# A change to a kernel

A Trainium2 kernel in raw Bass. Each change is traced through the code before it is run; then its result is given, and at the end why.

## The inputs

From the reference program:

~~~python
D_MODEL = 1024
BATCH = 1
SEQ = 2048
DEPTH = 1
DEC_BATCH = 8
DEC_SEQ = 16
PAST_LEN = 1024
CHUNK = 64
D_MIX = D_MODEL
D_A = D_MIX // 2
A_GROUPS = 4
A_GROUP_DIM = D_A // A_GROUPS
GMLP_CHUNK = 128
D_B = D_MIX - D_A
B_HEADS = 8
B_HEAD_DIM = D_B // B_HEADS
CONV_WIDTH = 4
LRU_C = 8.0
N_GROUPS = 4
EXPERTS_PER_GROUP = 8
N_EXPERTS = N_GROUPS * EXPERTS_PER_GROUP
TOP_K_INNER = 2
D_EXPERT = D_MODEL // 2
MOE_BLOCK = 128
EPS = 1e-6
kernel_name = "hymba_gmlp_rglru_hier_moe_stream_step"
~~~

The reference program's inputs, by name, type and shape:

~~~text
x_prompt: float32 [1, 2048, 1024]
x_sample: float32 [8, 16, 1024]
state_conv: float32 [1, 8, 3, 512]
state_rglru: float32 [1, 8, 512]
norm1_g: float32 [1, 1024]
w_in: float32 [1, 1024, 2048]
gmlp_ln_g: float32 [1, 512]
gmlp_ln_b: float32 [1, 512]
gmlp_w_s: float32 [1, 4, 128, 128]
gmlp_b_s: float32 [1, 4, 128]
conv_w: float32 [1, 4, 512]
conv_b: float32 [1, 512]
lru_w_a: float32 [1, 8, 64, 64]
lru_b_a: float32 [1, 8, 64]
lru_w_x: float32 [1, 8, 64, 64]
lru_b_x: float32 [1, 8, 64]
lru_lambda: float32 [1, 512]
w_out: float32 [1, 1024, 1024]
norm2_g: float32 [1, 1024]
router_group_w: float32 [1, 1024, 4]
router_group_b: float32 [1, 4]
router_expert_w: float32 [1, 1024, 32]
router_expert_b: float32 [1, 32]
expert_w_gate: float32 [1, 32, 1024, 512]
expert_w_up: float32 [1, 32, 1024, 512]
expert_w_down: float32 [1, 32, 512, 1024]
final_norm_g: float32 [1024]
~~~

## The kernel

This version passes the check below. Parts that the changes do not touch are left out, as marked.

~~~python
from contextlib import ExitStack
import concourse.bass as bass
from concourse import mybir
ALU = mybir.AluOpType
ACT = mybir.ActivationFunctionType
AX = mybir.AxisListType
F32 = mybir.dt.float32
U32 = mybir.dt.uint32
I32 = mybir.dt.int32
BF16 = mybir.dt.bfloat16
P = 128
D = 1024
KD = D // P
DA = 512
NC = DA // P
GT = 2
G = GT * P
SEQ = 2048
NPG = SEQ // G
STREAMS, FRAMES = 8, 16
NTOK = SEQ + STREAMS * FRAMES
NTILE = NTOK // P
TAPS = 4
NG, EPG = 4, 8
NE = NG * EPG
DE = 512
KE = DE // P
SIZES = (180, 156, 140, 132, 128)
CH = SIZES[0]
R1 = CH - P
RT = 64
CPE = -(-NTOK // CH)
SLOTS = CPE * CH
TMIN = 66
NW = NE + 1
EPS = 1e-6
GELU_C = 0.7978845608028654
BANKS = 8
BANK = 512
N_PAD = 96
RG = 4
LH = P // 2
DW = D + 16
FAR = 65536
class PsumJobs:
    def __init__(self, segments, begins):
        self.first, self.per, self.where = {}, {}, {}
# ... lines 48 to 59 left out
    def bank(self, seg, job):
        return self.where[seg, job][0]
    def before(self, seg, it, job):
        b, u = self.where[seg, job]
        return it * self.per[seg][b] + (self.first[seg][b] + u)
def group_jobs(tiles, prev, ahead, plain=False):
    jobs = []
    for t in range(2):
        jobs += [f"xb{t}"] + ([f"lp{t - 1}"] if 0 < t <= prev else [])
        jobs += [f"h2T{t}a", f"h2T{t}b"] if t < prev else []
    jobs += (["lg0"] if prev else []) + ["v0"] + (["lp1"] if prev > 1 else [])
    jobs += [f"v{t}" for t in range(1, tiles)] + (["lg1"] if prev > 1 else [])
    jobs += [f"ga{c}" for c in range(NC)] + ["gg0", "gg1"] + (["pf"] if prev else [])
    jobs += [f"s{t}" for t in range(tiles)] + ["u0", "u1"]
    jobs += [f"xT{j}" for j in range(4)] if ahead else []
    return jobs + (["p2", "p4", "p1", "p5", "p6", "p3", "p7@p2"] if not plain
                   else [f"o{t}{h}" for t in range(tiles) for h in range(2)])
PAIRS = range(KD // 2)
JOBS = PsumJobs([
# ... lines 79 to 87 left out
], {"chunk": 1})
def squares(g, what, t):
    if what == "in":
        if isinstance(g, int) and g == 0:
            return t
        return (g - 1) * 2 * GT + GT + t
    if isinstance(g, int) and g >= NPG - 1:
        return (NPG - 1) * 2 * GT + GT + 1 + (g - NPG + 1) * GT + t
    return g * 2 * GT + 2 * GT + t
def hymba_step(nc, a):
    with ExitStack() as ctx:
        def sb(name, shape, dt=F32):
            return ctx.enter_context(nc.sbuf_tensor(name, shape, dt))
        def sem(name):
            return ctx.enter_context(nc.semaphore(name))
        acc = nc.dram_tensor("acc_rows", [NTOK, DW], F32).ap()
        mixed = nc.dram_tensor("w_mixed", [3, P, 4 * BANK], F32).ap()
        h2_rows = nc.dram_tensor("h2_rows", [NTOK, D], F32).ap()
        table = nc.dram_tensor("slot_table", [NE * SLOTS + CH, 2], U32).ap()
# ... lines 107 to 112 left out
        xa, xr = rows_m[:, 0], rows_m[:, 1]
# ... lines 114 to 141 left out
        before = sb("before", [P, P], BF16)
# ... lines 143 to 227 left out
        ps = [ctx.enter_context(nc.psum_tensor(f"ps{b}", [P, BANK], F32)) for b in range(BANKS)]
# ... lines 229 to 250 left out
        xa_loaded = [sem(f"xa_loaded{t}") for t in range(GT)]
# ... lines 252 to 288 left out
        ix_loaded = sem("ix_loaded")
        xg_loaded = sem("xg_loaded")
        sg_ready = sem("sg_ready")
        nx_loaded = sem("nx_loaded")
# ... lines 293 to 312 left out
        def wait(eng, s, value):
            if not (isinstance(value, int) and value <= 0):
                eng.wait_ge(s, value)
        def wait_full(eng, seg, it, job):
            eng.wait_ge(psum_full[JOBS.bank(seg, job)], JOBS.before(seg, it, job) + 1)
            return ps[JOBS.bank(seg, job)]
        def wait_free(eng, seg, it, job):
            wait(eng, psum_read[JOBS.bank(seg, job)], JOBS.before(seg, it, job))
            return ps[JOBS.bank(seg, job)]
        def wait_out(eng, seg, it, job):
            eng.wait_ge(psum_read[JOBS.bank(seg, job)], JOBS.before(seg, it, job) + 1)
        def full(seg, job):
            return psum_full[JOBS.bank(seg, job)]
        def read(seg, job):
            return psum_read[JOBS.bank(seg, job)]
        pads = iter(range(N_PAD))
        def carry(eng):
            n = next(pads)
            return eng.tensor_tensor(pad[:, n:n + 1], mhalf[:, 0:1], mhalf[:, 0:1], ALU.mult)
        N_CONST = 12
        def size_ends(eng):
            return [0] + [eng.value_load(plan[0:1, 2 * P + k:2 * P + k + 1], min_val=2 * k + 4, max_val=P - 2)
                          for k in range(len(SIZES))]
        def rest_width(size):
            return RT // 2 if size - P <= RT // 2 else RT
        block = ctx.enter_context(nc.Block())
        @block.sync
        def _(sp):
            def load_x(g, t, dst, s):
                sp.dma_start(dst[:, t], a["x"].rearrange("(n p) d -> n p d", p=P)[bass.ds(g * GT + t, 1)]
                             .rearrange("a p d -> p (a d)")).then_inc(s[t], 16)
            for t in range(GT):
                load_x(0, t, xa, xa_loaded)
            sp.dma_start(g1row, a["norm1_g"]).then_inc(g1row_loaded, 16)
            win = a["w_in"].rearrange("(k p) n -> p k n", p=P)
            def load_w(lo, n, s):
                sp.dma_start(w_in_v[:, :, lo:lo + n], win[:, :, lo:lo + n]).then_inc(s, 16)
# ... lines 350 to 387 left out
            for t in range(GT):
                load_x(1, t, xa, xa_loaded)
            sp.wait_ge(const_pool, 5)
            tv = table[0:NE * SLOTS].rearrange("(q p n) c -> q p (n c)", p=NE * CPE // 4, n=CH)
# ... lines 392 to 398 left out
            def quarter(i, j):
                return a["w_out"].rearrange("(k p) n -> p k n", p=P)[:, 4 * i:4 * i + 4, j * BANK:(j + 1) * BANK]
            def load_q(s, src):
                sp.dma_start(w_q[s], src).then_inc(wo_loaded[s], 16)
            def load_mixed(s, i):
                sp.dma_start(w_flat[s], mixed[i]).then_inc(wo_loaded[s], 16)
            for s, (i, j) in ((3, (0, 0)), (2, (0, 1)), (1, (1, 0)), (0, (1, 1))):
                load_q(s, quarter(i, j))
            def keep_mixed():
                sp.wait_ge(mix_ready, 2)
                sp.dma_start(mixed[1], w_flat[2]).then_inc(wo_loaded[2], 16)
                sp.wait_ge(mix_ready, 4)
                sp.dma_start(mixed[0], w_flat[0]).then_inc(wo_loaded[0], 16)
                sp.dma_start(mixed[2], w_flat[1]).then_inc(wo_loaded[1], 16)
                sp.wait_ge(wo_loaded[2], 32)
                load_q(2, quarter(0, 0))
                sp.wait_ge(wo_loaded[0], 32)
                load_q(0, quarter(1, 0))
            def rows(dst, g, t):
                n = g * GT + t
                return dst[0:NTOK].rearrange("(n p) d -> n p d", p=P)[bass.ds(n, 1)].rearrange("a p d -> p (a d)")
            def group(seg, it, g, nxt, tiles):
                for t in range(nxt):
                    if t == 0:
                        wait_full(sp, seg, it, "xT3")
                    load_x(g + 2, t, xa, xa_loaded)
                def store_x1(t, job):
                    wait_out(sp, seg, it, job)
                    sp.dma_start(rows(acc, g, t)[:, 0:D], xr[:, t]).then_inc(acc_stored[t], 16)
                if seg in ("loop", "final"):
                    wait_full(sp, seg, it, "p2")
                    load_mixed(0, 0)
                    wait_full(sp, seg, it, "p4")
                    load_q(1, quarter(1, 1))
                    wait_full(sp, seg, it, "p1")
                    load_mixed(2, 1)
                    if seg == "final":
                        wait_full(sp, seg, it, "p5")
                        load_q(3, quarter(0, 1))
                    wait_full(sp, seg, it, "p6")
                    load_q(0, quarter(1, 0))
                    if seg != "final":
                        wait_full(sp, seg, it, "p3")
                        load_mixed(1, 2)
                    store_x1(0, "p3")
                    wait_full(sp, seg, it, "p7")
                    load_q(2, quarter(0, 0))
                    store_x1(1, "p7")
                else:
                    for t in range(tiles):
                        store_x1(t, f"o{t}1")
                for t in range(tiles):
                    sp.wait_ge(h2_ready[t], g + 1)
                    sp.dma_start(rows(h2_rows, g, t), h2[:, t]).then_inc(h2_stored[t], 16)
            def next_xr(seg, it, g, tiles):
                for t in range(tiles):
                    sp.wait_ge(h2_stored[t], 16 * g)
                    sp.wait_ge(acc_stored[t], 16 * g)
                    load_x(g, t, xr, xr_loaded)
            group("first", 0, 0, GT, GT)
            sp.dma_start(g2c[:], a["norm2_g"].rearrange("a (k p) -> p k a", p=P), allow_slow_non_contiguous=True).then_inc(g2c_loaded, 16)
            keep_mixed()
# ... lines 461 to 468 left out
            sp.dma_start(a["conv_p"], xbT[:, :, 0:TAPS - 1]).then_inc(state_out, 16)
            sp.wait_ge(h_ready, NPG)
            sp.dma_start(a["h_p"], hlast[:]).then_inc(state_out, 16)
            next_xr("last", 0, NPG, 1)
            sp.wait_ge(vn_ready, GT * NPG + 1)
            sp.dma_start(a["v_s"], vn[:, 0]).then_inc(state_out, 16)
            wait_out(sp, "last", 0, "xb1")
            for c in range(NC):
                sp.dma_start(a["conv_s"][:, c], xbs[:, c, :, FRAMES:FRAMES + TAPS - 1]).then_inc(state_out, 16)
            sp.wait_ge(h_ready, NPG + 1)
            sp.dma_start(a["h_s"], h0s[:]).then_inc(state_out, 16)
            wait_full(sp, "last", 0, "u1")
            def gate_up(e, i):
                for dst, src in ((wg_e[i], a["w_gate"]), (wu_e[i], a["w_up"])):
                    sp.dma_start(dst, src.rearrange("e (k p) f -> e p k f", p=P)[bass.ds(e, 1)]
                                 .rearrange("a p k f -> p (a k) f")).then_inc(w_loaded[i][0], 16)
            def down(e, i):
                sp.dma_start(wd_e[i], a["w_down"].rearrange("e (f p) d -> e p f d", p=P)[bass.ds(e, 1)]
                             .rearrange("a p f d -> p (a f) d")).then_inc(w_loaded[i][1], 16)
            gate_up(0, 0)
            group("last", 0, NPG, 0, 1)
            down(0, 0)
            sp.wait_ge(xn_ready, GT * NPG + 1)
            sp.dma_start(g1b[:], a["final_g"].broadcast_to([P, D])).then_inc(fg_loaded, 16)
            sp.wait_ge(acc_stored[0], 16 * (NPG + 1))
            sp.wait_ge(h2_stored[0], 16 * (NPG + 1))
            wait_out(sp, "early", 0, "plan")
            chunks = sp.value_load(plan[0:1, 2 * P + len(SIZES) - 1:2 * P + len(SIZES)], min_val=2 * len(SIZES) + 2, max_val=P - 2)
            def expert(q):
                return sp.value_load(plan[0:1, bass.ds(q, 1)], min_val=0, max_val=NE - 1)
            e = expert(1)
            gate_up(e, 1)
            down(e, 1)
            e = expert(2)
            wait_full(sp, "early", 0, "lgu")
            gate_up(e, 0)
            wait_full(sp, "early", 0, "rs")
            down(e, 0)
            e = expert(3)
            wait_full(sp, "chunk", 1, f"gu{KE - 1}")
            gate_up(e, 1)
            wait_full(sp, "chunk", 1, "rs")
            down(e, 1)
            with sp.Fori(4, chunks, 2) as q:
                for i in range(2):
                    e = expert(q + i)
                    wait_full(sp, "chunk", q + i - 2, f"gu{KE - 1}")
                    gate_up(e, i)
                    wait_full(sp, "chunk", q + i - 2, "rs")
                    down(e, i)
            sp.wait_ge(state_out, 16 * (NC + 4))
            for t in range(GT):
                n = NPG + (t == 0)
                sp.wait_ge(acc_stored[t], 16 * n)
                sp.wait_ge(h2_stored[t], 16 * n)
        @block.gpsimd
        def _(pool):
            def made(ins, s=const_pool):
                ins.then_inc(s, 1)
# ... lines 528 to 549 left out
            def root(col, n):
                pool.wait_ge(sq_ready, n + 1)
                carry(pool)
                nc.gpsimd.tensor_scalar(rstd[:, col:col + 1], ssq[:, col:col + 1], 1.0 / D, EPS, ALU.mult,
                                        ALU.add).then_inc(rs_link, 1)
                pool.wait_ge(rs_link, n + 1)
                nc.gpsimd.tensor_tensor(rstd[:, col:col + 1], rstd[:, col:col + 1], mhalf[:, 0:1],
                                        ALU.pow).then_inc(rs_ready, 1)
# ... lines 558 to 566 left out
            for t in range(GT):
                root(t, squares(0, "in", t))
            pool.wait_ge(const_dma, 16 * N_CONST)
            pool.wait_ge(wsTs_loaded, 16 * STREAMS)
# ... lines 571 to 574 left out
            def scatter(n, t):
                pool.wait_ge(slot_ready, n + 1)
                carry(pool)
                for k in range(2):
                    pool.indirect_dma_start(table, bass.IndirectOffsetOnAxis(ap=slot[:, t, k:k + 1], axis=0),
                                            pay[:, t, k, :], None).then_inc(scattered, 16)
            def mix():
                wait_full(pool, "first", 0, "o11")
                nc.gpsimd.tensor_tensor(w_flat[3], w_flat[2], w_flat[3], ALU.subtract).then_inc(mix_ready, 1)
                nc.gpsimd.tensor_tensor(w_flat[2], w_flat[0], w_flat[2], ALU.subtract).then_inc(mix_ready, 1)
                pool.wait_ge(mix_ready, 1)
                nc.gpsimd.tensor_tensor(w_flat[0], w_flat[0], w_flat[3], ALU.subtract).then_inc(mix_ready, 1)
                pool.wait_ge(mix_ready, 3)
                nc.gpsimd.tensor_tensor(w_flat[1], w_flat[1], w_flat[0], ALU.subtract).then_inc(mix_ready, 1)
            def gather(h, tokens=NTOK):
                n = half_rows[h]
                pool.indirect_dma_start(xg[0:n, h, :], None, h2_rows[0:tokens],
                                        bass.IndirectOffsetOnAxis(ap=idx_in[0:n, h, 0:1], axis=0),
                                        bounds_check=tokens - 1, oob_is_err=False).then_inc(xg_loaded, 16)
            def early_index():
                pool.wait_ge(scattered, 16 * 2 * GT * NPG)
                pool.dma_start(idx_in[:, 0, :], table[0:P]).then_inc(ix_loaded, 16)
            def early_rows():
                for t in range(GT):
                    pool.wait_ge(h2_stored[t], 16 * NPG)
                pool.wait_ge(q_ready, NPG + 1)
                pool.wait_ge(ix_loaded, 16)
                gather(0, SEQ)
            def group(g, tiles, prev, ahead):
                for t in range(tiles):
                    pool.wait_ge(var_ready, g * GT + t + 1)
                    carry(pool)
                    nc.gpsimd.tensor_scalar(vrs[:, t], vmv[:, t, :, 1], EPS, None, ALU.add).then_inc(vrs_link, 1)
                    pool.wait_ge(vrs_link, g * GT + t + 1)
                    nc.gpsimd.tensor_tensor(vrs[:, t], vrs[:, t], mhalf[:], ALU.pow).then_inc(vrs_ready, 1)
                for t in range(ahead):
                    root(t, squares(g + 1, "in", t))
                for t in range(prev):
                    scatter((g - 1) * GT + t, t)
                if ahead == 0:
                    early_index()
                for t in range(tiles):
                    root(GT + t, squares(g, "x1", t))
                if ahead == 0:
                    early_rows()
                if prev:
                    pool.wait_ge(scattered, 16 * 2 * GT * g)
                    pool.nop().then_inc(pay_free, 1)
# ... lines 623 to 631 left out
            def load_index_at(row, dst, s):
                pool.dma_start(dst[:, 0, :], table[bass.ds(row, P)]).then_inc(s, 16)
                pool.dma_start(dst[0:R1, 1, :], table[P:][bass.ds(row, R1)]).then_inc(s, 16)
            pool.dma_start(idx_in[0:R1, 1, :], table[P:CH]).then_inc(ix_loaded, 16)
            load_index_at(0, idx_nx, nx_loaded)
            for t in range(GT):
                pool.wait_ge(h2_stored[t], 16 * (NPG + (t == 0)))
                pool.wait_ge(acc_stored[t], 16 * (NPG + (t == 0)))
            wait_full(pool, "last", 0, "o01")
            pool.wait_ge(ix_loaded, 32)
            gather(1)
            wait_out(pool, "early", 0, "plan")
            chunks = pool.value_load(plan[0:1, 2 * P + len(SIZES) - 1:2 * P + len(SIZES)], min_val=2 * len(SIZES) + 2, max_val=P - 2)
            final_q = pool.value_load(plan[0:1, 2 * P + len(SIZES):2 * P + len(SIZES) + 1], min_val=2 * len(SIZES) + 1, max_val=P - 3)
            def load_index(q, dst, s):
                row = pool.value_load(plan[0:1, bass.ds(q + P, 1)], min_val=0, max_val=NE * SLOTS)
                load_index_at(row, dst, s)
            def carried(n):
                pool.wait_ge(moe_carry, n)
                carry(pool).then_inc(moe_carry, 1)
            def gather_rows():
                for h in range(2):
                    gather(h)
            pool.wait_ge(xg_loaded, 32)
            load_index(1, idx_in, ix_loaded)
            pool.wait_ge(ix_loaded, 64)
            wait_full(pool, "early", 0, "p3")
            wait_full(pool, "early", 0, "l1")
            gather_rows()
            load_index_at(0, idx_y, y_stored)
            pool.nop().then_inc(yrs_ready, 1)
            pool.nop().then_inc(moe_carry, 5)
            def fetch_rows():
                for h, n in enumerate(half_rows):
                    pool.indirect_dma_start(part[0:n, h, :], None, acc,
                                            bass.IndirectOffsetOnAxis(ap=idx_out[0:n, h, 0:1], axis=0),
                                            bounds_check=NTOK - 1, oob_is_err=False).then_inc(part_loaded, 16)
            def roots(n):
                pool.wait_ge(ysq_ready, 2 * n + 3)
                carried(7 * n + 3)
                nc.gpsimd.tensor_scalar(rstd[:, 0:2], ssq[:, 0:2], 1.0 / D, EPS, ALU.mult,
                                        ALU.add).then_inc(yms_ready, 1)
                pool.wait_ge(yms_ready, n)
                nc.gpsimd.tensor_tensor(rstd[:, 0:2], rstd[:, 0:2], mhalf[:, 0:2], ALU.pow).then_inc(yrs_ready, 1)
            def store_rows(n, c):
                pool.wait_ge(iy_ready, n)
                pool.wait_ge(yfin_ready, 2 * n)
                carried(c)
                for h, r in enumerate(half_rows):
                    pool.indirect_dma_start(a["y"], bass.IndirectOffsetOnAxis(ap=idx_y[0:r, h, 0:1], axis=0),
                                            yfin[h], None,
                                            bounds_check=NTOK - 1, oob_is_err=False).then_inc(y_stored, 16)
            def row_numbers(n):
                nc.gpsimd.tensor_copy(tok2[:, :, 0:1], idx_out[:, :, 0:1]).then_inc(tok_link, 1)
                pool.wait_ge(tok_link, n + 1)
                nc.gpsimd.tensor_tensor(tok2[:, :, 1:2], tok2[:, :, 0:1], far[:], ALU.add).then_inc(tok_ready, 1)
            def next_rows(q, c):
                pool.wait_ge(nx_loaded, 32 * q + 32)
                carried(c)
                nc.gpsimd.tensor_copy(idx_out[:], idx_nx[:]).then_inc(io_ready, 1)
                pool.wait_ge(io_ready, q + 1)
                carried(c + 1)
                fetch_rows()
                row_numbers(q)
            def more_rows(q, seg, c):
                pool.wait_ge(ix_loaded, 32 * q + 96)
                wait_full(pool, seg, q, "xT3")
                carried(c)
                gather_rows()
                load_index(q + 1, idx_nx, nx_loaded)
            def finish(q, more):
# ... lines 703 to 709 left out
                if more:
                    pool.wait_ge(xg_loaded, 32 * q + 64)
                    load_index(q + 2, idx_in, ix_loaded)
                roots(q)
                pool.wait_ge(part_stored, 32 * q)
# ... lines 715 to 720 left out
            pool.wait_ge(marks_ready, 3)
            pool.wait_ge(xg_loaded, 64)
            load_index(2, idx_in, ix_loaded)
            next_rows(0, 5)
            more_rows(0, "early", 7)
# ... lines 726 to 731 left out
            store_rows(chunks, 7 * chunks + 4)
            pool.wait_ge(xg_loaded, 32 * chunks + 32)
            pool.wait_ge(nx_loaded, 32 * chunks)
            pool.wait_ge(part_stored, 32 * final_q)
            pool.wait_ge(y_stored, 32 * chunks + 32)
        @block.tensor
        def _(pe):
            def inputs(seg, it, tiles, have):
                n = tiles * P
                pe.wait_ge(xn_ready, have)
                for j in range(4):
                    bank = wait_free(pe, seg, it, f"xT{j}")
                    for kk in range(2):
                        for t in range(tiles):
                            mm = pe.transpose(bank[:, kk * n + t * P:kk * n + (t + 1) * P],
                                              xa[:, t, (2 * j + kk) * P:(2 * j + kk + 1) * P], ident[:])
                    mm.then_inc(full(seg, f"xT{j}"), 1)
            def group(seg, it, g, tiles, prev, ahead):
                n = tiles * P
                def channels(kind, lo, p):
                    bank = wait_free(pe, seg, it, f"{kind}{p}")
                    for cc in range(2):
                        col = lo + (2 * p + cc) * P
                        for k in range(KD):
                            mm = pe.matmul(bank[:, cc * n:(cc + 1) * n], w_in_v[:, k, col:col + P], hT[:, k, 0:n],
                                           start=(k == 0), stop=(k == KD - 1))
                    mm.then_inc(full(seg, f"{kind}{p}"), 1)
                def first_use(s, count):
                    if seg == "first":
                        pe.wait_ge(s, count)
                first_use(xb_loaded, 16)
# ... lines 763 to 774 left out
                for t in range(tiles):
                    bank = wait_free(pe, seg, it, f"v{t}")
                    for k in range(KD):
                        if t == 1 and prev > 1 and k == 0:
                            halves(seg, it, 1)
                        if t == 1 and prev > 1 and k == 4:
                            fold_halves(seg, it, 1)
                        mm = pe.matmul(bank[:, :], hT[:, k, t * P:(t + 1) * P], w_in_v[:, k, DA:2 * DA],
                                       start=(k == 0), stop=(k == KD - 1))
                    mm.then_inc(full(seg, f"v{t}"), 1)
                if prev > 1 and tiles == 1:
                    halves(seg, it, 1)
                first_use(const_dma, 16 * N_CONST)
                for p in range(2):
                    banks = [wait_free(pe, seg, it, f"ga{2 * p + h}") for h in range(2)]
                    for cc in range(2):
                        c = 2 * p + cc
                        pe.wait_ge(xc_ready, NC * g + c + 1)
                        for h in range(2):
# ... lines 794 to 796 left out
                            if cc:
                                mm.then_inc(full(seg, f"ga{2 * p + h}"), 1)
                    if prev > 1 and tiles == 1 and p == 0:
                        fold_halves(seg, it, 1)
                first_use(w1_loaded[3], 16)
# ... lines 802 to 815 left out
                for p in range(2):
                    channels("u", 0, p)
                if ahead:
                    inputs(seg, it, ahead, (g + 1) * GT + ahead)
                if seg in ("loop", "final"):
                    products(seg, it, g)
                else:
                    where, counts = (((3, 2), (1, 0)), (1, 1, 1, 1)) if seg == "first" else \
                        (((2, 3), (0, 1)), (2 * NPG + 1, 2 * NPG - 1, 2 * NPG + 1, 2))
                    wait_out(pe, seg, it, "u1")
                    for x, count in enumerate(counts):
                        pe.wait_ge(wo_loaded[x], 16 * count)
                    for t in range(tiles):
                        for i in range(2):
                            if i:
                                pe.wait_ge(cat_ready, g + 1)
                            for h in range(2):
                                bank = wait_free(pe, seg, it, f"o{t}{h}")
                                for k in range(4):
                                    mm = pe.matmul(bank[:, :], catT[:, 4 * i + k, t * P:(t + 1) * P],
                                                   w_q[where[i][h]][:, k, :], start=(i == 0 and k == 0),
                                                   stop=(i == 1 and k == 3))
                                if i:
                                    mm.then_inc(full(seg, f"o{t}{h}"), 1)
                if ahead:
                    wait_out(pe, seg, it, "xT3")
            def products(seg, it, g):
                def product(job, lhs, s):
                    bank = wait_free(pe, seg, it, job)
                    for k in range(4):
                        mm = pe.matmul(bank[:, :], lhs[:, k, :], w_q[s][:, k, :], start=(k == 0), stop=(k == 3))
                    mm.then_inc(full(seg, job), 1)
# ... lines 848 to 880 left out
            def halves(seg, it, t):
                bank = wait_free(pe, seg, it, f"lp{t}")
                wait_out(pe, seg, it, f"h2T{t}b")
                for k in range(0, KD, 2):
                    for h in range(2):
                        mm = pe.matmul(bank[h * LH:(h + 1) * LH, 0:P], rw[:, k + h, :], h2T[:, k + h, :],
                                       start=(k == 0), stop=(k == KD - 2))
                mm.then_inc(full(seg, f"lp{t}"), 1)
            def fold_halves(seg, it, t):
                bank = wait_free(pe, seg, it, f"lg{t}")
                wait_out(pe, seg, it, f"lp{t}")
                pe.matmul(bank[:, 0:NG + NE], lgT[:], fold[:], start=True, stop=True).then_inc(full(seg, f"lg{t}"), 1)
            def logits(seg, it, t):
                bank = wait_free(pe, seg, it, f"lg{t}")
                wait_out(pe, seg, it, f"h2T{t}b")
                if seg == "tail":
                    pe.wait_ge(rwg_ready, 1)
                for k in range(KD):
                    mm = pe.matmul(bank[:, 0:NG + NE], h2T[:, k, :], rw[:, k, 0:NG + NE], start=(k == 0), stop=(k == KD - 1))
                mm.then_inc(full(seg, f"lg{t}"), 1)
            def count_places(seg, it, tiles, gp):
                bank = wait_free(pe, seg, it, "pf")
                n = tiles * NE
                pe.wait_ge(hot_ready, gp * GT + tiles)
                pe.matmul(bank[:, 0:n], before[:], picked[:, 0:tiles, :], start=True, stop=True)
                mm = pe.matmul(bank[:, n:2 * n], each[:], picked[:, 0:tiles, :], start=True, stop=True)
                mm.then_inc(full(seg, "pf"), 1)
            def keep_awake(n):
                for _ in range(n):
                    pe.matmul(ps[BANKS - 1][:, 0:P], ones[:, 0:P], ones[:, 0:P], start=True, stop=True)
# ... lines 911 to 920 left out
            wait_out(pe, "start", 0, "xT3")
            group("first", 0, 0, GT, 0, GT)
            pe.wait_ge(const_dve, 3)
            pe.wait_ge(fold_ready, 2)
            with pe.Fori(1, NPG - 1) as g:
                group("loop", g - 1, g, GT, GT, GT)
            group("final", 0, NPG - 1, GT, GT, 1)
            group("last", 0, NPG, 1, GT, 0)
            turn("tail", 0, 0, NPG)
            logits("tail", 0, 0)
            def columns(seg, q, n, size):
                pe.wait_ge(xg_loaded, 32 * n + 32)
                for j in PAIRS:
                    bank = wait_free(pe, seg, q, f"xT{j}")
                    for k in range(2):
                        for h, n in enumerate((P, TMIN) if size > P else (P,)):
                            at = k * (BANK // 2) + h * P
                            mm = pe.transpose(bank[:, at:at + n], xg[0:n, h, (2 * j + k) * P:(2 * j + k + 1) * P],
                                              ident[0:n, 0:n])
                    mm.then_inc(full(seg, f"xT{j}"), 1)
            def plan_rows():
                bank = wait_free(pe, "early", 0, "plan")
                pe.wait_ge(diag_ready, 1)
                for i in range(2):
                    mm = pe.matmul(bank[:, i * P:(i + 1) * P], ones[:, 0:P], diag[:, i, :], start=True, stop=True)
                mm.then_inc(full("early", "plan"), 1)
            def gate_up(seg, q, i, f, size, between=None):
                bank = wait_free(pe, seg, q, f"gu{f}")
                for m, w in enumerate((wg_e[i], wu_e[i])):
                    if m and between:
                        between()
                    for k in range(KD):
                        mm = pe.matmul(bank[:, m * CH:m * CH + size], w[:, k, f * P:(f + 1) * P],
                                       xTm[:, k, 0:size],
                                       start=(k == 0), stop=(k == KD - 1))
                mm.then_inc(full(seg, f"gu{f}"), 1)
            def rest_rows(seg, q, i, size):
                bank = wait_free(pe, seg, q, "rs")
                w = rest_width(size)
                n = D * w // P
                for f in range(KE):
                    for x in range(P // w):
                        mm = pe.matmul(bank[x * w:(x + 1) * w, 0:n], hTm[:, f, P:P + w], wd_e[i][:, f, x * n:(x + 1) * n],
                                       start=(f == 0), stop=(f == KE - 1))
                mm.then_inc(full(seg, "rs"), 1)
            def early_chunk():
                count_places("tail", 0, 1, NPG)
                pe.wait_ge(xg_loaded, 16)
                for j in PAIRS:
                    bank = wait_free(pe, "early", 0, f"p{j}")
                    for k in range(2):
                        mm = pe.transpose(bank[:, k * P:(k + 1) * P], xg[:, 0, (2 * j + k) * P:(2 * j + k + 1) * P], ident[:])
                    mm.then_inc(full("early", f"p{j}"), 1)
                pe.wait_ge(w_loaded[0][0], 32)
                wait_out(pe, "early", 0, "p3")
                for f in range(KE - 1):
                    gate_up("early", 0, 0, f, P)
                gate_up("early", 0, 0, KE - 1, P, plan_rows)
                wait_out(pe, "early", 0, f"gu{KE - 1}")
                pe.wait_ge(w_loaded[0][1], 16)
                for x in range(2):
                    rows = wait_free(pe, "early", 0, f"m{x}")
                    for f in range(KE):
                        mm = pe.matmul(rows[:, :], hTm[:, f, 0:P], wd_e[0][:, f, x * BANK:(x + 1) * BANK],
                                       start=(f == 0), stop=(f == KE - 1))
                    mm.then_inc(full("early", f"m{x}"), 1)
                pe.wait_ge(xg_loaded, 32)
                for j in range(2):
                    bank = wait_free(pe, "early", 0, f"l{j}")
                    for k in range(4):
                        kk = 4 * j + k
                        mm = pe.transpose(bank[:, k * TMIN:(k + 1) * TMIN], xg[0:TMIN, 1, kk * P:(kk + 1) * P],
                                          ident[0:TMIN, 0:TMIN])
                    mm.then_inc(full("early", f"l{j}"), 1)
                bank = wait_free(pe, "early", 0, "lgu")
                wait_out(pe, "early", 0, "l0")
                wait_out(pe, "early", 0, "l1")
                for k in range(KD):
                    for m, w in enumerate((wg_e[0], wu_e[0])):
# ... lines 1000 to 1014 left out
            def chunk(q, i, size):
                pe.wait_ge(w_loaded[i][0], 16 * (q - i) + 32)
                for f in range(KE):
                    gate_up("chunk", q, i, f, size)
                columns("chunk", q, q + 1, size)
                wait_out(pe, "chunk", q, f"gu{KE - 1}")
                pe.wait_ge(w_loaded[i][1], 8 * (q - i) + 16)
                def token_rows(job, lo, n):
                    bank = wait_free(pe, "chunk", q, job)
                    for f in range(KE):
                        mm = pe.matmul(bank[:, 0:n], hTm[:, f, 0:P], wd_e[i][:, f, lo:lo + n],
                                       start=(f == 0), stop=(f == KE - 1))
                    mm.then_inc(full("chunk", job), 1)
# ... lines 1028 to 1041 left out
        def _(act):
            def h2_columns(seg, it, t, gp, sq_n):
                if seg != "tail":
                    act.wait_ge(sq_ready, sq_n)
                for i, half in enumerate("ab"):
                    bank = wait_full(act, seg, it, f"h2T{t}{half}")
                    nc.scalar.copy(h2T[:, 4 * i:4 * i + 4, :], bank[:, :].rearrange("p (k n) -> p k n", k=4))\
                        .then_inc(read(seg, f"h2T{t}{half}"), 1)
            def halves(seg, it, t):
                bank = wait_full(act, seg, it, f"lp{t}")
                nc.scalar.copy(lgT[:], bank[:, 0:P]).then_inc(read(seg, f"lp{t}"), 1)
            def router_exp(t, gp):
                act.wait_ge(dv_ready, gp * GT + t + 1)
                nc.scalar.activation(dv[:, t, 0:NG + 1], dv[:, t, 0:NG + 1], ACT.Exp).then_inc(dve_exp, 1)
            def square(src, col, n, junk=h2T[:].rearrange("p a b -> p (a b)")):
                wait(act, sq_ready, n)
                nc.scalar.activation(junk, src, ACT.Square,
                                     accum_out=ssq[:, col:col + 1]).then_inc(sq_ready, 1)
            def input_columns(seg, it, tiles):
                n = tiles * P
                for j in range(4):
                    bank = wait_full(act, seg, it, f"xT{j}")
                    nc.scalar.copy(hT[:, 2 * j:2 * j + 2, 0:n], bank[:, 0:2 * n].rearrange("p (k n) -> p k n", k=2))\
                        .then_inc(read(seg, f"xT{j}"), 1)
            def group(seg, it, g, tiles, prev, ahead):
                n = tiles * P
                act.wait_ge(halo_ready, g + 1)
                for p in range(2):
                    if 0 < p <= prev:
                        h2_columns(seg, it, p - 1, g - 1, squares(g - 1, "x1", prev - 1) + 1)
                    bank = wait_full(act, seg, it, f"xb{p}")
                    if seg == "last":
                        for cc in range(2):
                            ins = nc.scalar.copy(xbs[:, 2 * p + cc, :, TAPS - 1:],
                                                 bank[:, cc * n:(cc + 1) * n].rearrange("p (s f) -> p s f", f=FRAMES))
                    else:
                        ins = nc.scalar.copy(xbT[:, 2 * p:2 * p + 2, TAPS - 1:],
                                             bank[:, 0:2 * n].rearrange("p (c n) -> p c n", c=2))
                    ins.then_inc(read(seg, f"xb{p}"), 1)
                if prev > 0:
                    halves(seg, it, 0)
                if prev > 1:
                    h2_columns(seg, it, 1, g - 1, squares(g - 1, "x1", prev - 1) + 1)
                    halves(seg, it, 1)
                for t in range(ahead):
                    act.wait_ge(xa_loaded[t], 16 * g + 32)
                    square(xa[:, t], t, squares(g + 1, "in", t))
                for j in range(NC):
                    bank = wait_full(act, seg, it, f"ga{j}")
                    h = j % 2
                    r = slice(LH * h, LH * (h + 1))
                    for cc in range(2):
                        c = j - h + cc
                        for m in range(2):
                            ins = nc.scalar.activation(ri[r, m, c, 0:n], bank[LH * m:LH * (m + 1), cc * n:(cc + 1) * n],
                                                       ACT.Sigmoid, bias=nb[r, m, c:c + 1])
                    ins.then_inc(read(seg, f"ga{j}"), 1)
                if seg == "first":
                    act.wait_ge(table_ready, 16 * 6)
                    act.wait_ge(const_dve, 8)
                wait_out(act, seg, it, f"ga{NC - 1}")
                for c in range(NC):
                    nc.scalar.activation(aT[:, c, 0:n], ri[:, 0, c, 0:n], ACT.Exp, scale=nsp[:, c:c + 1])
                    nc.scalar.activation(ri[:, 0, c, 0:n], ri[:, 0, c, 0:n], ACT.Tanh, scale=nsp[:, c:c + 1])\
                        .then_inc(at_ready, 1)
                for t in range(prev):
                    router_exp(t, g - 1)
                for p in range(2):
                    if p:
                        act.wait_ge(q_ready, g + 1)
                        nc.scalar.activation(qT[:, :, 0:n], qT[:, :, 0:n], ACT.Sqrt, scale=-1.0).then_inc(gain_ready, 1)
                    bank = wait_full(act, seg, it, f"gg{p}")
                    v = bank[:, 0:2 * n].rearrange("p (c n) -> p c n", c=2)
                    nc.scalar.copy(gS[:, 2 * p:2 * p + 2, 0:n], v)
                    nc.scalar.activation(gt[:, 2 * p:2 * p + 2, 0:n], v, ACT.Square)\
                        .then_inc(read(seg, f"gg{p}"), 1)
                act.wait_ge(gin_ready, g + 1)
                nc.scalar.activation(gt[:, :, 0:n], gt[:, :, 0:n], ACT.Tanh, scale=GELU_C).then_inc(gth_ready, 1)
                if ahead:
                    input_columns(seg, it, ahead)
                if seg == "last":
                    return
                for t in range(tiles):
                    wait_out(act, seg, it, ("p3", "p7")[t] if seg in ("loop", "final") else f"o{t}1")
                    square(xr[:, t], GT + t, squares(g, "x1", t))
            for t in range(GT):
                act.wait_ge(xa_loaded[t], 16)
                square(xa[:, t], t, squares(0, "in", t))
            input_columns("start", 0, GT)
            act.wait_ge(conv_loaded, 16 * 6)
# ... lines 1132 to 1137 left out
            nc.scalar.activation(lamt[:, 2], lamt[:, 1], ACT.Ln, bias=ones[:, 0:1]).then_inc(act_link, 1)
            group("first", 0, 0, GT, 0, GT)
            with act.Fori(1, NPG - 1) as g:
                group("loop", g - 1, g, GT, GT, GT)
            group("final", 0, NPG - 1, GT, GT, 1)
            group("last", 0, NPG, 1, GT, 0)
            act.wait_ge(sq_ready, squares(NPG, "x1", 0))
            h2_columns("tail", 0, 0, NPG, 0)
            wait_out(act, "last", 0, "o01")
            wait_full(act, "last", 0, "u1")
            square(xr[:, 0], GT, squares(NPG, "x1", 0), hT.rearrange("p k n -> p (k n)")[:, 0:D])
            def x_columns(seg, q, size):
                for j in PAIRS:
                    bank = wait_full(act, seg, q, f"xT{j}")
                    nc.scalar.copy(xTm[:, 2 * j:2 * j + 2, 0:size], bank[:, :].rearrange("p (x n) -> p x n", x=2)[:, :, 0:size])\
                        .then_inc(read(seg, f"xT{j}"), 1)
            def row_squares(n):
                for h, r in enumerate(half_rows):
                    act.wait_ge(added, 2 * n + 1 + h)
                    act.wait_ge(ysq_ready, 2 * n + 1 + h)
                    act.wait_ge(yrs_ready, n)
                    nc.scalar.activation(junk[0:r], ysb[0:r, h, 0:D], ACT.Square, accum_out=ssq[0:r, h:h + 1])\
                        .then_inc(ysq_ready, 1)
            def chunk(q, size):
                for f in range(KE):
                    if f == KE - 1:
                        row_squares(q)
                    bank = wait_full(act, "chunk", q, f"gu{f}")
                    nc.scalar.activation(sg[:, f, 0:size], bank[:, 0:size], ACT.Silu).then_inc(sg_ready, 1)
                x_columns("chunk", q, size)
                act.wait_ge(part_stored, 32 * q)
                act.wait_ge(yfin_ready, 2 * q)
                for x in range(2):
                    token_rows("chunk", q, x, BANK // 2 if x and size == P else BANK)
            def token_rows(seg, q, x, n):
                bank = wait_full(act, seg, q, f"m{x}")
                nc.scalar.copy(ysb[:, 0, x * BANK:x * BANK + n], bank[:, 0:n]).then_inc(read(seg, f"m{x}"), 1)
# ... lines 1175 to 1203 left out
        def _(dve):
            V = nc.vector
            def linked(s):
                state = [0, 0]
                def start(base):
                    state[0], state[1] = base, 0
                def link(ins):
                    state[1] += 1
                    ins.then_inc(s, 1)
                    dve.wait_ge(s, state[0] + state[1])
                return start, link, state
# ... lines 1215 to 1218 left out
            def input_rows(g, tiles):
                for t in range(tiles):
                    dve.wait_ge(rs_ready, squares(g, "in", t) + 1)
                    V.scalar_tensor_tensor(out=xa[:, t], in0=xa[:, t], scalar=rstd[:, t:t + 1], in1=g1b[:],
                                           op0=ALU.mult, op1=ALU.mult).then_inc(xn_ready, 1)
            V.memset(ones[:], 1.0).then_inc(const_dve, 1)
# ... lines 1225 to 1232 left out
            for t in range(GT):
                dve.wait_ge(rs_ready, squares(0, "in", t) + 1)
                for h in range(2):
                    bank = wait_full(dve, "start", 0, f"gb{h}")
                    x = xa[:, t, h * BANK:(h + 1) * BANK]
                    ins = V.scalar_tensor_tensor(out=x, in0=x, scalar=rstd[:, t:t + 1], in1=bank[:, :],
                                                 op0=ALU.mult, op1=ALU.mult)
# ... lines 1240 to 1250 left out
            MAIN, CHOOSE, ASSIGN = 22, 13, 9
            def group(seg, it, g, tiles, prev, ahead):
                n = tiles * P
                start_m(g * MAIN)
# ... lines 1255 to 1272 left out
                if prev > 0:
                    choose(seg, it, 0, g - 1)
                if seg == "first":
                    dve.wait_ge(const_dma, 16 * N_CONST)
                for t in range(tiles):
# ... lines 1278 to 1289 left out
                    ins.then_inc(read(seg, f"v{t}"), 1)
                    if t == 0 and prev > 1:
                        choose(seg, it, 1, g - 1)
                    wait_out(dve, seg, it, f"v{t}")
                    link(V.tensor_tensor(vn[:, t], vn[:, t], lngb[:], ALU.mult))
                    V.tensor_tensor(vn[:, t], vn[:, t], lnbb[:], ALU.add).then_inc(vn_ready, 1)
                wait_out(dve, seg, it, f"ga{NC - 1}")
                if seg == "first":
                    dve.wait_ge(table_ready, 16 * 6)
                iv, rv, av, qv = ri[:, 1, :, 0:n], ri[:, 0, :, 0:n], aT[:, :, 0:n], qT[:, :, 0:n]
# ... lines 1300 to 1337 left out
                def mixer_a():
                    for p in range(2):
                        bank = wait_full(dve, seg, it, f"u{p}")
                        V.tensor_tensor(catT[:, 2 * p:2 * p + 2, 0:n], bank[:, 0:2 * n].rearrange("p (c n) -> p c n", c=2),
                                        sS[:, 2 * p:2 * p + 2, 0:n], ALU.mult).then_inc(read(seg, f"u{p}"), 1)
# ... lines 1343 to 1386 left out
                def add(job, t, h):
                    bank = wait_full(dve, seg, it, job)
                    x = xr[:, t, h * BANK:(h + 1) * BANK]
                    return V.tensor_tensor(x, bank[:, :], x, ALU.add)
# ... lines 1391 to 1418 left out
                for t in range(tiles):
                    dve.wait_ge(rs_ready, squares(g, "x1", t) + 1)
                    V.scalar_tensor_tensor(out=h2[:, t], in0=xr[:, t], scalar=rstd[:, GT + t:GT + t + 1], in1=g2b[:],
                                           op0=ALU.mult, op1=ALU.mult).then_inc(h2_ready[t], 1)
# ... lines 1423 to 1459 left out
            def take_places(seg, it, tiles):
                bank = wait_full(dve, seg, it, "pf")
                V.tensor_copy(places[:, 0:64 * tiles], bank[:, 0:64 * tiles]).then_inc(read(seg, "pf"), 1)
# ... lines 1463 to 1499 left out
            def gated(seg, q, f, size):
                bank = ps[JOBS.bank(seg, f"gu{f}")]
                dve.wait_ge(sg_ready, KE * q + f + 1)
                V.tensor_tensor(hTm[:, f, 0:size], bank[:, CH:CH + size], sg[:, f, 0:size], ALU.mult)\
                    .then_inc(read(seg, f"gu{f}"), 1)
# ... lines 1505 to 1560 left out
            V.tensor_copy(plan[0:1, 0:2 * P], bank[0:1, 0:2 * P]).then_inc(read("early", "plan"), 1)
# ... lines 1562 to 1577 left out
            def norm_rows(n):
                dve.wait_ge(y_stored, 32 * n)
                dve.wait_ge(oy_ready, n)
                V.tensor_copy(idx_y[:, :, 0:1], offy[:]).then_inc(iy_ready, 1)
                dve.wait_ge(yrs_ready, n + 1)
                for h, r in enumerate(half_rows):
                    V.scalar_tensor_tensor(out=yfin[h], in0=ysb[0:r, h, 0:D], scalar=rstd[0:r, h:h + 1],
                                           in1=g1b[0:r], op0=ALU.mult, op1=ALU.mult).then_inc(yfin_ready, 1)
# ... lines 1586 to 1599 left out
            def rest_rows(seg, q, size):
                bank = wait_full(dve, seg, q, "rs")
                w = rest_width(size)
                n = D * w // P
                for x in range(P // w):
                    ins = V.tensor_copy(ysb[0:size - P, 1, x * n:(x + 1) * n], bank[x * w:x * w + size - P, 0:n])
                ins.then_inc(read(seg, "rs"), 1)
            def early_chunk():
                bank = wait_full(dve, "early", 0, "lgu")
                dve.wait_ge(sgl_ready, 1)
                V.tensor_tensor(hrow[0:RT], bank[RT:, :], sgl, ALU.mult).then_inc(read("early", "lgu"), 1)
                bank = wait_full(dve, "early", 0, "lh")
                V.tensor_copy(hTm[:, :, P:CH], bank[:, 0:KE * TMIN].rearrange("p (f n) -> p f n", f=KE)[:, :, 0:R1])\
                    .then_inc(read("early", "lh"), 1)
                rest_rows("early", 0, CH)
                wait_out(dve, "early", 0, "rs")
# ... lines 1616 to 1626 left out
def kernel(**inputs):
# ... lines 1628 to 1652 left out
    aps = {n: nc.dram_tensor(f"in_{n}", v.shape, F32, kind="ExternalInput").ap() for n, v in arrays.items()}
    aps |= {n: nc.dram_tensor(f"out_{n}", v, F32, kind="ExternalOutput").ap() for n, v in outs.items()}
# ... lines 1655 to 1663 left out
~~~

## The check

Each version is built for the chip and then run in the instruction-level simulator with its race detector on. The run must end, and the outputs must be finite and agree with the reference within bounds. A version can fail by a data race, a semaphore race, a deadlock, NaN or inf, wrong values, a read of memory that it has not written, or a refusal by the build. The simulator fills memory that was never written with NaN and refuses most reads of bytes that still belong to an earlier tile.

## Change 1, to the kernel above

~~~diff
--- before.py
+++ after.py
@@ -487,6 +487,7 @@
                              .rearrange("a p f d -> p (a f) d")).then_inc(w_loaded[i][1], 16)
             gate_up(0, 0)
             group("last", 0, NPG, 0, 1)
+            sp.wait_ge(xg_loaded, 16)
             down(0, 0)
             sp.wait_ge(xn_ready, GT * NPG + 1)
             sp.dma_start(g1b[:], a["final_g"].broadcast_to([P, D])).then_inc(fg_loaded, 16)
@@ -497,7 +498,9 @@
             def expert(q):
                 return sp.value_load(plan[0:1, bass.ds(q, 1)], min_val=0, max_val=NE - 1)
             e = expert(1)
+            sp.wait_ge(ix_loaded, 64)
             gate_up(e, 1)
+            sp.wait_ge(xg_loaded, 48)
             down(e, 1)
             e = expert(2)
             wait_full(sp, "early", 0, "lgu")
@@ -656,8 +659,9 @@
             load_index(1, idx_in, ix_loaded)
             pool.wait_ge(ix_loaded, 64)
             wait_full(pool, "early", 0, "p3")
+            gather(0)
             wait_full(pool, "early", 0, "l1")
-            gather_rows()
+            gather(1)
             load_index_at(0, idx_y, y_stored)
             pool.nop().then_inc(yrs_ready, 1)
             pool.nop().then_inc(moe_carry, 5)
@@ -944,11 +948,9 @@
                 for i in range(2):
                     mm = pe.matmul(bank[:, i * P:(i + 1) * P], ones[:, 0:P], diag[:, i, :], start=True, stop=True)
                 mm.then_inc(full("early", "plan"), 1)
-            def gate_up(seg, q, i, f, size, between=None):
+            def gate_up(seg, q, i, f, size):
                 bank = wait_free(pe, seg, q, f"gu{f}")
                 for m, w in enumerate((wg_e[i], wu_e[i])):
-                    if m and between:
-                        between()
                     for k in range(KD):
                         mm = pe.matmul(bank[:, m * CH:m * CH + size], w[:, k, f * P:(f + 1) * P],
                                        xTm[:, k, 0:size],
@@ -973,9 +975,10 @@
                     mm.then_inc(full("early", f"p{j}"), 1)
                 pe.wait_ge(w_loaded[0][0], 32)
                 wait_out(pe, "early", 0, "p3")
-                for f in range(KE - 1):
+                for f in range(KE):
+                    if f == KE - 1:
+                        plan_rows()
                     gate_up("early", 0, 0, f, P)
-                gate_up("early", 0, 0, KE - 1, P, plan_rows)
                 wait_out(pe, "early", 0, f"gu{KE - 1}")
                 pe.wait_ge(w_loaded[0][1], 16)
                 for x in range(2):
@@ -1083,9 +1086,12 @@
                 if prev > 1:
                     h2_columns(seg, it, 1, g - 1, squares(g - 1, "x1", prev - 1) + 1)
                     halves(seg, it, 1)
-                for t in range(ahead):
-                    act.wait_ge(xa_loaded[t], 16 * g + 32)
-                    square(xa[:, t], t, squares(g + 1, "in", t))
+                def next_squares():
+                    for t in range(ahead):
+                        act.wait_ge(xa_loaded[t], 16 * g + 32)
+                        square(xa[:, t], t, squares(g + 1, "in", t))
+                if seg != "first":
+                    next_squares()
                 for j in range(NC):
                     bank = wait_full(act, seg, it, f"ga{j}")
                     h = j % 2
@@ -1097,6 +1103,7 @@
                                                        ACT.Sigmoid, bias=nb[r, m, c:c + 1])
                     ins.then_inc(read(seg, f"ga{j}"), 1)
                 if seg == "first":
+                    next_squares()
                     act.wait_ge(table_ready, 16 * 6)
                     act.wait_ge(const_dve, 8)
                 wait_out(act, seg, it, f"ga{NC - 1}")
~~~

### Trace

1. The hunks, in order.
 - sp, after `group("last", ...)`: adds `sp.wait_ge(xg_loaded, 16)` before `down(0, 0)`, which writes `wd_e[0]`.
 - sp, expert 1: adds `ix_loaded` ≥ 64 before `gate_up(e, 1)` and `xg_loaded` ≥ 48 before `down(e, 1)`.
 - pool: `gather_rows()` becomes `gather(0)`, the wait for `l1`, then `gather(1)`. It touches `xg`, `idx_in` and `xg_loaded`.
 - pe: `gate_up` loses `between`.
 - pe: `plan_rows()` moves from the middle of `gu3` to before it. It touches the banks of `plan` and `gu3`, and `diag_ready`.
 - act: the squares of the next input move into `next_squares`, called before the `ga` loop except in "first".
 - act, "first": the call comes after the `ga` loop. It touches `xa`, `ssq`, `h2T` as junk, and `sq_ready`.

2. Can `xg_loaded` ≥ 16 on sp hang? The increment is from `gather(0, SEQ)` in `early_rows()`. Pool needs `h2_stored[t]` ≥ 16·NPG = 128, `q_ready` ≥ 9 and `ix_loaded` ≥ 16, and before that `root(GT, ...)` of the last group.
 - The eight `h2_stored` DMAs per t are issued by sp in groups 0 to 7, before this wait.
 - sp leaves `group("last")` only after `h2_ready[0]` ≥ 9, and that DVE instruction itself waits for `rs_ready` of the last x1 root. Pool is therefore past that root.
 - `q_ready` ≥ 9 is needed by ACT in the last group for `gain_ready`, and ACT then passes on to its tail square. It was met before that root.
 - `ix_loaded` 16 comes from `early_index()`, after `scattered` ≥ 16·2·2·8 = 512, whose DMAs pool issues itself.
 None of these needs `down(0, 0)` or the `final_g` load. The wait ends.

3. Does the later `down(0, 0)` starve a reader? PE waits `w_loaded[0][1]` ≥ 16 before `m0`. That PE wait follows `p0..p3`, which themselves need `xg_loaded` ≥ 16, so it has no part in producing the 16. Delay only.

4. Can `ix_loaded` ≥ 64 hang sp? The increments are 16 (early), 32 (`idx_in[0:R1, 1]`), then `load_index(1, idx_in, ix_loaded)` with two DMAs to 64. Pool issues that pair after `xg_loaded` ≥ 32. The 32 comes from `gather(1)`, which needs `h2_stored[0]` and `acc_stored[0]` at 144, `o01`, and `ix_loaded` 32. sp issued both stores in `group("last")`. Pool also needs `plan` read, and sp has already waited for that itself. No cycle.

5. Can `xg_loaded` ≥ 48 hang sp? It needs the second `gather(0)`, after `ix_loaded` 64 and `p3` full. `p3` is filled by PE before the early gate/up work, from `xg_loaded` 16. With `gather(0)` now ahead of the `l1` wait, 48 does not depend on `l1`. Even `l1` needs `xg_loaded` 32 and `w_loaded[0][1]`, both already issued. What sp issues after it, `down(e, 1)` and expert 2, is not read by the early `p`, `gu`, `m` or `l` jobs. It ends.

6. Is 48 a value that several increments can meet? The second `gather(0)` raises 32 to 48 and `gather(1)` 48 to 64; both can be in flight once `l1` is full. The Trainium skill warns that, with two DMAs in flight on one semaphore, a threshold can be met by a mixture of their engine completions.
 - The new 48 guards no bytes: after it sp loads `wd_e[1]`, which neither gather touches. Early passage gives no wrong data.
 - The wait for 16 looks alike: no wait on `xg_loaded` stands between the first `gather(0)` and the first `gather(1)`. PE's existing wait for 16 reads `xg[:, 0]` in that same situation, and that version passes the check. Both gathers come from one issuing engine, pool.
 - The count never goes down and no clear is printed, so a late check still sees at least 48.
 A semaphore report here remains the main residue.

7. Is `xg[:, 0]` free when `gather(0)` is issued? Its readers are `p0..p3`, transposes of `xg[:, 0, ...]`. `p3` full is incremented by the last one, and TensorE matmuls complete in program order. The remaining early reader is `l0`/`l1`, on `xg[0:TMIN, 1, ...]`, a different index. `gather(1)` still follows `l1` full. The WAR on each half has its own wait.

8. Is `idx_in` stable? `ix_loaded` ≥ 64 covers both halves before `gather(0)`. The next overwrite, `load_index(2, idx_in, ix_loaded)`, waits for `xg_loaded` ≥ 64, the full total of both gathers. The first pair's index reads ended with the wait for 32.

9. PE's `plan_rows`. Before, it ran with `gu3` open, so `plan` cannot be a later job on the bank of `gu3` that waits for its read; that would have hung. `gu3` signals only at its end, so anything `plan_rows` waited for (`diag_ready` ≥ 1, `wait_free` of `plan`) was reached without `gu3` being full. Moving it ahead of eight unsignalled matmuls adds no dependency.
 For f = 0, 1, 2 the loop calls `gate_up` alone; at f = 3 `plan_rows`, then `gate_up`. All four `gu` jobs are still issued once. The matmuls of `gu3` at columns 0 to 127 and 180 to 307 keep their start flags. Other callers in `chunk` pass five arguments, which the signature accepts.

10. ACT "first": could the later squares close a cycle? They wait `xa_loaded[t]` ≥ 32 and `sq_ready` ≥ 2 + t. sp issues both `load_x(1, t, ...)` before its wait for `const_pool`, in the prologue. Now ACT must first see `ga0..ga3` full, which need `xc_ready` 1 to 4 from DVE and the v jobs on PE.
 Pool in "first" handles `vrs` for both tiles before `root(t, squares(1, "in", t))`, so `vrs_ready` does not wait behind the late squares. The only consumer of these roots is `input_rows(1)`; its call in the DVE group is in left-out lines. The printed order puts `xT` after `u` on PE, so `xn_ready` 4 is needed only there. Whether the DVE call stands before its conv work cannot be read.

11. Data under the moved squares: `xa` is overwritten by `load_x(2, ...)` after `xT3` full, which follows `xn_ready`, then `rs_ready`, then the square. The `ssq` columns had their former values read before `rs_ready` of group 0, and ACT passed that through `input_columns("start")`. `h2T` has prev = 0 in "first", so no `h2T` or `lp` job there; the first `h2_columns` in the loop waits `sq_ready` 6, after the squares. `next_squares` with ahead = 0 in "last" is an empty loop, and "final" runs one trip, as before.

12. Weighing. Each added wait has its producer upstream, and each shifted access keeps an ordering line. The riskiest new access is the second `gather(0)` into `xg[:, 0]`, closed by `wait_full(pool, "early", 0, "p3")`. The remaining doubts are the unseen place of `input_rows` on DVE in "first" and the shared count at 48. The forecast is a pass.

Verdict before the run: it passes the check (chance of passing: 86 in 100).

### Result

The version failed with a semaphore race.

~~~text
SemaphoreRace: SP (I-325) waits for semaphore $189 xg_loaded >= 48, which can be met by Pool (I-746) (incremented it to 48) and also by Pool (I-750) (incremented it to 64): on hardware the wait may pass after either.
~~~

## Trying a fix

Step 6 found it: SP's new `xg_loaded` wait for 48 counts the second `gather(0)` (32 to 48), while Pool issues `gather(1)` (48 to 64) ordered after neither. The patch makes Pool wait for each `gather(0)`, also before the first `gather(1)`.

~~~diff
--- before.py
+++ after.py
@@ -643,4 +643,5 @@
             wait_full(pool, "last", 0, "o01")
             pool.wait_ge(ix_loaded, 32)
+            pool.wait_ge(xg_loaded, 16)
             gather(1)
             wait_out(pool, "early", 0, "plan")
@@ -662,4 +663,5 @@
             gather(0)
             wait_full(pool, "early", 0, "l1")
+            pool.wait_ge(xg_loaded, 48)
             gather(1)
             load_index_at(0, idx_y, y_stored)
~~~

Each `gather(1)` now starts only after the full 16 or 48 has arrived, so the increments to 32 and 64 are ordered after those that SP counts. Both new waits are met by gathers that Pool has already issued, so neither can deadlock, and no total changes. Later gathers already follow Pool's wait for 64. The remaining risk is a second fault in the moved squares or `plan_rows`, where left-out lines matter. Chance of passing: 88 in 100.

The patched version passed the check.

The run confirms that the two Pool waits together pass the check; it was not run on a chip. The wait for 48 cures the reported race and gives up the overlap of the second `gather(0)` with `gather(1)`. That Pool must wait for each `gather(0)` is not shown for 16: PE's wait for 16 passed without it, and no run tested that hunk alone. A semaphore of its own for each half should also do by the rule below; it was not run.

## Why change 1 failed

The rule is the checker's: an increment that could meet a wait in place of one that it counts must be ordered after the wait, or after the increments that it counts. The Trainium skill's DMA page gives the hardware ground: engines finish independently, and DMAs in flight on one semaphore can fill a threshold with mixed completions. Before the change no printed wait stopped between the two gathers of the second pair; those after it asked for the total. If the wait for 48 passed early on a chip, the load of `wd_e[1]` would only be issued sooner, as it could be before the change; this was not run.

The trace in hindsight. The forecast of the change was wrong. Step 6 found the place, noted that both gathers "can be in flight once `l1` is full", and left a semaphore report as "the main residue". Against it the step set "The new 48 guards no bytes" and "The count never goes down". Neither answers a semaphore race, which concerns which increment meets the wait, not what the wait protects. "Both gathers come from one issuing engine" is no order either: the Trainium skill says that two DMAs through one engine are not ordered.

The comparison with PE's existing wait was drawn for the added wait for 16 and says nothing for 48. The patched version adds a Pool wait for 16 too, so its pass does not settle why the count of 16 is accepted. Step 12 named the second `gather(0)` as the riskiest new access, while the fault lay in the added wait.

To carry over. When a wait is added at an intermediate count of a DMA semaphore, check that the next DMA on it is issued only after that count is known to be reached, or after the wait itself. That the wait guards no bytes does not excuse it from the semaphore-race check.
